# A change to a kernel

A Trainium2 kernel in raw Bass. Each change is traced through the code before it is run; then its result is given, and at the end why.

## The inputs

From the reference program:

~~~python
D_MODEL = 1024
BATCH = 1
SEQ = 256
DEPTH = 2
DEC_BATCH = 8
DEC_SEQ = 8
PAST_LEN = 256
PAGE_SIZE = 128
N_RET_LAYERS = DEPTH // 2
N_MOBA_LAYERS = DEPTH - N_RET_LAYERS
RET_HEADS = 4
RET_DK = D_MODEL // RET_HEADS
RET_DV = 2 * RET_DK
RET_VW = RET_HEADS * RET_DV
RET_CHUNK = 128
ROPE_BASE = 10000.0
MOBA_HEADS = 8
MOBA_HD = D_MODEL // MOBA_HEADS
MOBA_W = MOBA_HEADS * MOBA_HD
MOBA_BLOCK = 256
MOBA_TOPK = 3
MOBA_Q_BLOCK = 64
REL_BUCKETS = 32
REL_MAX_DIST = 128
EPS = 1e-6
kernel_name = "yoco_retention_moba_step"
_drawn_inputs = setup_inputs
def setup_inputs(seed: int = 0) -> dict:
    key = jax.random.key(seed)
    ks = jax.random.split(key, 20)
    n_pages = PAST_LEN // PAGE_SIZE
    n_used = DEC_BATCH * n_pages
    n_phys = n_used + n_used // 4
    def nrm(k, shape, scale):
        return jax.random.normal(k, shape, jnp.float32) * scale
    def gain(k, shape):
        return 1.0 + 0.02 * jax.random.normal(k, shape, jnp.float32)
    ret_in_w = 2 * RET_HEADS * RET_DK + 2 * RET_VW
    return {
        "x_prompt": nrm(ks[0], (BATCH, SEQ, D_MODEL), 1.0),
        "x_sample": nrm(ks[1], (DEC_BATCH, DEC_SEQ, D_MODEL), 1.0),
        "state_ret": nrm(ks[2], (N_RET_LAYERS, DEC_BATCH, RET_HEADS, RET_DK, RET_DV), RET_DK ** -0.5),
        "cache_k": nrm(ks[3], (n_phys, PAGE_SIZE, MOBA_HEADS, MOBA_HD), 1.0),
        "cache_v": nrm(ks[4], (n_phys, PAGE_SIZE, MOBA_HEADS, MOBA_HD), 1.0),
        "page_table": jax.random.permutation(ks[5], n_phys)[:n_used].reshape(DEC_BATCH, n_pages).astype(jnp.int32),
        "ret_norm_w": gain(ks[6], (N_RET_LAYERS, D_MODEL)),
        "ret_w_in": nrm(ks[7], (N_RET_LAYERS, D_MODEL, ret_in_w), D_MODEL ** -0.5),
        "ret_gn_w": gain(ks[8], (N_RET_LAYERS, RET_HEADS, RET_DV)),
        "ret_w_out": nrm(ks[9], (N_RET_LAYERS, RET_VW, D_MODEL), RET_VW ** -0.5),
        "kv_norm_w": gain(ks[10], (D_MODEL,)),
        "w_kv": nrm(ks[11], (D_MODEL, 2 * MOBA_W), D_MODEL ** -0.5),
        "k_norm_w": gain(ks[12], (MOBA_HD,)),
        "moba_norm_w": gain(ks[13], (N_MOBA_LAYERS, D_MODEL)),
        "moba_w_in": nrm(ks[14], (N_MOBA_LAYERS, D_MODEL, 2 * MOBA_W), D_MODEL ** -0.5),
        "q_norm_w": gain(ks[15], (N_MOBA_LAYERS, MOBA_HD)),
        "moba_w_out": nrm(ks[16], (N_MOBA_LAYERS, MOBA_W, D_MODEL), MOBA_W ** -0.5),
        "rel_bias": nrm(ks[17], (REL_BUCKETS, MOBA_HEADS), 0.5),
    }
def setup_inputs(seed=0):
    import zlib
    import numpy as np
    out = dict(_drawn_inputs(seed))
    spreads = {}
    factors = {'ret_gn_w': 5.472,
     'kv_norm_w': 2.907,
     'k_norm_w': 3.073,
     'moba_norm_w': 8.0,
     'q_norm_w': 8.0}
    for name, (base, spread) in spreads.items():
        noise = np.random.default_rng([zlib.crc32(name.encode()), seed]).standard_normal(out[name].shape)
        drawn = base * np.exp(spread * noise) if base else spread * noise
        out[name] = __import__('jax').numpy.asarray(drawn.astype(out[name].dtype))
    for name, factor in factors.items():
        out[name] = (out[name] * factor).astype(out[name].dtype)
    return out
~~~

## The kernel

This version passes the check below. Parts that the changes do not touch are left out, as marked.

~~~python
import math
from contextlib import ExitStack
import numpy as np
import concourse.bass as bass
from concourse import mybir
F32 = mybir.dt.float32
F32R = mybir.dt.float32r
I32 = mybir.dt.int32
ALU = mybir.AluOpType
ACT = mybir.ActivationFunctionType
AX = mybir.AxisListType
P = 128
D = 1024
KT = D // P
TP, TS = 256, 64
T = TP + TS
NSEQ, NEW = 8, 8
RH, DK, DV = 4, 256, 512
MH, HD = 8, 128
PAST, PAGE = 256, 128
NPG = PAST // PAGE
EPS = 1e-6
MASKED = -1e30
BUCKETS, MAX_DIST = 32, 128
CW = 2048
RAW = 3
NST = 8
NCP = 4
FAR = PAST + NEW - 1
LINE = 392
TOK = [(0, P), (P, P), (TP, TS)]
PAIRED = ("rv", "mk", "mv", "mo")
TILES = {"rq": 2, "rk": 2, "rv": 3, "rg": 2, "ro": 2, "mq": 2, "mk": 3, "mv": 3, "mg": 2, "mo": 3}
LOG_DECAY = [math.log1p(-(2.0 ** (-5 - h))) for h in range(RH)]
C_COS, C_SIN = 0, T
C_DS = 2 * T
C_QD = C_DS + RH * TS
C_KDP = C_QD + RH * TS
C_KDS = C_KDP + 2 * RH
C_SEL = C_KDS + RH
C_SB = C_SEL + TS
C_DT = C_SB
C_N = C_DT + RH * TP
def shape_constants():
    half = DK // 2
    inv = np.float32(10000.0) ** (-np.arange(half, dtype=np.float32) / half)
    pos = np.concatenate([np.arange(TP), PAST + np.tile(np.arange(NEW), NSEQ)]).astype(np.float32)
    ang = (pos[None, :] * inv[:, None].astype(np.float32)).astype(np.float32).astype(np.float64)
    lg = np.array(LOG_DECAY)
    scale = DK ** -0.5
# ... lines 51 to 77 left out
def kp_banks(n):
    return (6, 7) if n % 2 else (3, 4)
def sb_bank(pair):
    return (6, 3, 5, 5)[pair]
def tile_order(kind, a, b):
    return (2, 0, 1) if (kind, a, b) == ("mo", 1, 1) else tuple(range(TILES[kind]))
def make_schedule():
    chunks, steps, use, used = [], [], {}, [0] * 8
    def fill(bank, *key):
        use[(*key, bank)] = used[bank]
        used[bank] += 1
# ... lines 89 to 145 left out
    def states(h):
        return [[("XC", h, 0)], [("UP", h, 0)], [("UP", h, 1)], [("XC", h, 1)], [("UP", h, 2)], [("UP", h, 3)],
                [("FX", h), ("GNA", h), ("SG", h)], [("US", h)], [("SS", h)], [("SR", h), ("SM", h)]]
    for kt in range(KT):
# ... lines 150 to 160 left out
    def halves(g):
        return [(g[2 * n], g[2 * n + 1]) for n in range(len(g) // 2)]
    g = [[] for _ in range(32)]
    for at, step in ((0, ("XC", 3, 0)), (1, ("SH", 2)), (2, ("XC", 3, 1)), (4, ("FX", 3)), (4, ("GNA", 3)), (5, ("SG", 3)),
                     (6, ("SS", 3)), (8, ("SR", 3)), (9, ("SM", 3)), (11, ("SH", 3)), (13, ("UP", 3, 0)), (16, ("UP", 3, 1)),
                     (19, ("UP", 3, 2)), (22, ("UP", 3, 3)), (24, ("US", 3))):
# ... lines 167 to 180 left out
    for kt in range(KT + 1):
# ... lines 182 to 233 left out
def build(nc, a):
    chunks, steps, use = make_schedule()
    nchunks = len(chunks)
    ctx = ExitStack()
    with ctx:
        def sb(name, shape, dt=F32, stack=ctx):
            return stack.enter_context(nc.sbuf_tensor(name, shape, dt))
        def sem(name):
            return ctx.enter_context(nc.semaphore(name))
# ... lines 243 to 245 left out
        xT = sb("xT", [P, KT, T])
        xn_hi = sb("xn_hi", [P, KT, T + TS], F32R)
        xn_lo = sb("xn_lo", [P, KT, T], F32R)
# ... lines 249 to 253 left out
        wcols = sb("wcols", [P, 48])
        eps = sb("eps", [P, 2])
        rsb = sb("rsb", [P, T])
        rms = sb("rms", [P, 4])
        pages = sb("pages", [1, NSEQ * NPG], I32)
        W_RET, W_KV, W_MOBA, W_GN, W_Q = 0, 8, 16, 24, 40
        ret = ExitStack()
        def rb(name, shape, dt=F32):
            return sb(name, shape, dt, ret)
        st = rb("st", [P, NST, 2 * DV])
# ... lines 264 to 266 left out
        raw_qk = rb("raw_qk", [P, 2, 2, T])
# ... lines 268 to 281 left out
        gs = rb("gs", [P, 4, T])
# ... lines 283 to 294 left out
        def mb(name, shape, dt=F32):
            return sb(name, shape, dt, moba)
# ... lines 297 to 326 left out
        bank = [ctx.enter_context(nc.psum_tensor(f"bank{i}", [P, 512], F32)) for i in range(8)]
        v_rows = nc.dram_tensor("v_rows", (NSEQ, 4, NEW, DV), F32, kind="Internal").ap()
        k_rows = nc.dram_tensor("k_rows", (NSEQ, 4, NEW, DK), F32, kind="Internal").ap()
        one_line = nc.dram_tensor("bias_line", (MH, LINE), F32, kind="Internal").ap()
        scratch = nc.dram_tensor("bias_lines", (P, MH, LINE), F32, kind="Internal").ap()
        x_loaded = [sem(f"x_loaded{t}") for t in range(3)]
        eye_loaded, wrow_loaded, cst_loaded = sem("eye_loaded"), sem("wrow_loaded"), sem("cst_loaded")
        roots_done, diag_done, wcols_done = sem("roots_done"), sem("diag_done"), sem("wcols_done")
        first_w_loaded, silu_done = sem("first_w_loaded"), sem("silu_done")
# ... lines 336 to 342 left out
        x_hi_done, x_lo_done = sem("x_hi_done"), sem("x_lo_done")
# ... lines 344 to 374 left out
            def __init__(self, eng, s):
                self.eng, self.s, self.n = eng, s, 0
            def __call__(self, ins):
                ins.then_inc(self.s, 1)
                self.n += 1
            def wait(self):
                self.eng.wait_ge(self.s, self.n)
        def await_free(pe, b, *key):
            if use[(*key, b)]:
                pe.wait_ge(bank_read[b], use[(*key, b)])
        def await_full(eng, b, *key):
            eng.wait_ge(bank_full[b], use[(*key, b)] + 1)
        def await_read(eng, b, *key):
            eng.wait_ge(bank_read[b], use[(*key, b)] + 1)
        def await_lo(eng, c, n):
            if c == 0 and n >= 2:
                eng.wait_ge(first_lo_done, n - 1)
            else:
                eng.wait_ge(w_lo_done, 4 * c + n + 1 - (2 if c else 0))
        def await_ks(eng, n):
            if n < 0:
                return
            if n % 8 == 7:
                await_full(eng, 5, "PS", n // 8)
            else:
                eng.wait_ge(ks_done, n + 1 - (n + 1) // 8)
        def window(n, bb):
            return wide[:, n, 24 * bb:24 * bb + 32]
        def x_pieces(c):
            return KT // 2 if chunks[c][0] in PAIRED else KT
        hi_parts = [s for s in steps if s[0] in ("YA", "PG")]
        lo_parts = [s for s in steps if s[0] in ("YB", "PG")]
        def y_hi(*step):
            return 3 * KT + hi_parts.index(step) + 1
        def y_lo(*step):
            return 3 * KT + lo_parts.index(step) + 1
        def await_ret_over(eng):
            for s in range(RH * NSEQ - NST, RH * NSEQ):
                eng.wait_ge(st_stored[s % NST], 16 * (s // NST + 1))
            eng.wait_ge(fin_stored, 16 * RH)
            eng.wait_ge(y_lo_done, RH)
        def qz_at(d):
            flat = qz[:, 256 * d:256 * d + 272].rearrange("p (g x) -> p g x", x=136)
            return flat[:, :, 0:P].rearrange("p g (j m) -> p g j m", m=32)[:, :, :, 0:NEW]
        def y_now(h):
            return raw_qk.ap().rearrange("p a e t -> p (a e) t") if h == 2 else scr[:, 0:4, :]
        def y_parts(h):
            k0 = 4 * (h % 2)
            hi, lo = (ym_hi, ym_lo) if h < 2 else (xn_hi, xn_lo)
            return hi[:, k0:k0 + 4, 0:T], lo[:, k0:k0 + 4, :]
        def up_bank(b, d):
            return (6, 7, 3, 4)[2 * (b % 2) + d]
        def tile_use(kind, i):
            c = [k for k, x in enumerate(chunks) if x[0] == kind and (kind not in PAIRED or x[2])][i // TILES[kind]]
            return next((s[3], *s[:3]) for s in steps if s[:3] == ("TILE", c, i % TILES[kind]))
        def await_chunk_used(eng, c):
            if chunks[c][0] in PAIRED and chunks[c][2] == 0:
                eng.wait_ge(pair_half, sum(x[0] in PAIRED and x[2] == 0 for x in chunks[0:c + 1]))
            else:
                await_full(eng, *next((s[3], *s[:3]) for s in steps if s[:3] == ("TILE", c, TILES[chunks[c][0]] - 1)))
# ... lines 435 to 448 left out
        def chunk_view(buf, c, s):
            return buf[:, s, :].rearrange("p (k n) -> p k n", k=x_pieces(c))
# ... lines 451 to 453 left out
        def out_rows(name):
            p, s = a[f"{name}_prompt"], a[f"{name}_sample"]
            if name != "y":
                p, s = p.rearrange("b t h d -> b t (h d)"), s.rearrange("b t h d -> b t (h d)")
            return [p[0, 0:P], p[0, P:TP], s.rearrange("b t d -> (b t) d")]
# ... lines 459 to 461 left out
        def _(sp):
            n_stored = [0]
            skew = MH * LINE - 1
            def store(dst, src):
                sp.dma_start(dst, src).then_inc(stored, 16)
                n_stored[0] += 16
            def load_chunk(c):
                if c >= nchunks:
                    return
                if c >= RAW:
                    await_lo(sp, c - RAW, 1)
                    await_lo(sp, c - RAW, 3)
                to, src = chunk_view(w_raw, c, c % RAW), chunk_source(c)
                if c == 0:
                    sp.dma_start(to[:, 0:KT // 2], src[:, 0:KT // 2]).then_inc(first_w_loaded, 16)
                    to, src = to[:, KT // 2:KT], src[:, KT // 2:KT]
                sp.dma_start(to, src).then_inc(w_loaded[c % RAW], 16)
            def load_state(s):
                if s >= RH * NSEQ:
                    return
                if s >= NST:
                    sp.wait_ge(st_stored[s % NST], 16 * (s // NST))
                elif s < 3:
                    await_full(sp, KT - 1, "X", KT - 1)
                    sp.wait_ge(roots_done, 2)
                sp.dma_start(st[:, s % NST, :].rearrange("p (k e) -> p k e", k=2),
                             st_dram[s % NSEQ, s // NSEQ]).then_inc(st_loaded[s % NST], 16)
            def store_state(s):
                for d in range(2):
                    await_read(sp, up_bank(s, d), "UP", s // NSEQ, s % NSEQ // 2)
                sp.dma_start(st_out[s % NSEQ, s // NSEQ],
                             st[:, s % NST, :].rearrange("p (k e) -> p k e", k=2)).then_inc(st_stored[s % NST], 16)
            def load_pair(pair):
                load_state(2 * pair)
                load_state(2 * pair + 1)
            def store_pair(pair):
                store_state(2 * pair)
                store_state(2 * pair + 1)
            def load_page(n):
                m, vals = n % 16, n >= 16
                if n >= 16 + NCP:
                    sp.wait_ge(pv_done, n - 15 - NCP)
                elif n >= NCP:
                    await_full(sp, kp_banks(n - NCP)[1], "KP", n - NCP)
                page = sp.value_load(pages[0:1, m:m + 1], min_val=0, max_val=a["cache_k"].shape[0] - 1)
                src = a["cache_v"] if vals else a["cache_k"]
                sp.dma_start(cache[:, n % NCP, :], src[bass.ds(page, 1)].rearrange("o p h d -> p (o h d)"))\
                    .then_inc(cache_loaded[n % NCP], 16)
            for t, (c0, m) in enumerate(TOK):
                sp.dma_start(st[0:m, t, :], x_rows[t]).then_inc(x_loaded[t], 16)
                if t == 0:
                    sp.dma_start(eye[:, :], a["c_eye"]).then_inc(eye_loaded, 16)
            sp.wait_ge(x_loaded[0], 16)
            load_chunk(0)
            load_chunk(1)
            sp.dma_start(cst[:, :], a["c_ret"][:, 0:C_SB]).then_inc(cst_loaded, 16)
            sp.dma_start(dt[:, :], a["c_ret"][:, C_DT:C_DT + TP]).then_inc(dt_loaded, 16)
            sp.dma_start(hot[:, :], a["c_hot"]).then_inc(table_loaded, 16)
            sp.dma_start(relb[:, :], a["rel_bias"]).then_inc(table_loaded, 16)
            for step in steps:
                kind = step[0]
                if kind == "CHUNK":
                    c = step[1]
                    load_chunk(c + 2)
                    if c == 3:
                        await_read(sp, 6, "BT")
                        sp.dma_start(one_line, line[:, :]).then_inc(line_stored, 16)
                        sp.dma_start(pages[:, :], a["page_table"].rearrange("b n -> (b n)").rearrange("(o n) -> o n", o=1))\
# ... lines 530 to 540 left out
                elif kind == "KT":
# ... lines 542 to 545 left out
                    for term, src in enumerate((vs_hi, vs_lo, vs_hi, vs_lo)):
                        sp.dma_start(v_rows[:, term], src[:, :].bitcast(F32)).then_inc(v_rows_stored, 16)
                    if h:
                        load_pair(4 * h + 3)
                elif kind == "SC":
# ... lines 551 to 554 left out
                    for term, src in enumerate((ks_hi, ks_hi, ks_lo, ks_lo)):
                        sp.dma_start(k_rows[:, term], src[:, :].bitcast(F32)).then_inc(k_rows_stored, 16)
                    sp.wait_ge(v_rows_stored, 64 * (h + 1))
                    if h:
# ... lines 559 to 608 left out
                elif kind == "KX" and step[1] % 2 == 0:
                    p = step[1] // 2
                    for t, (c0, m) in enumerate(TOK):
                        await_read(sp, *tile_use("mk", 3 * p + t))
                        sp.dma_start(k_out[t][:, 512 * p:512 * p + 512], rows[0:m, t, :]).then_inc(rows_stored, 16)
                elif kind == "SN":
# ... lines 615 to 617 left out
                elif kind == "YA" and step[1] == 0:
                    for t in range(3):
                        await_read(sp, *tile_use("mv", 3 + t))
                    for t, (c0, m) in enumerate(TOK):
                        store(v_out[t], mvp[:, t, :] if t < 2 else mvs[0:TS, :])
                elif kind == "TILE" and chunks[step[1]][0] == "mo":
                    p, t = chunks[step[1]][1], step[2]
                    await_read(sp, *tile_use("mo", 3 * p + t))
                    sp.dma_start(y_out[t][:, 512 * p:512 * p + 512], rows[0:TOK[t][1], t, :]).then_inc(rows_stored, 16)
            for s in range(RH * NSEQ - NST, RH * NSEQ):
                sp.wait_ge(st_stored[s % NST], 16 * (s // NST + 1))
            sp.wait_ge(fin_stored, 16 * RH)
            sp.wait_ge(rows_stored, 4 * 48)
            sp.wait_ge(stored, n_stored[0])
        @block.tensor
        def _(pe):
            def close(mm, b):
                mm.then_inc(bank_full[b], 1)
            def project(step):
                c, i, b, k0, k1 = step[1:]
                kind, h, part = chunks[c]
                paired = kind in PAIRED
                base = KT // 2 * part if paired else 0
                whole = c + 1 if paired and part == 0 else c
                tiles = [(i, b)]
                if c == 0:
                    if i == 1:
                        return
                    tiles = [(0, b), (1, tile_use("rq", 1)[0])]
                    await_free(pe, *tile_use("rq", 1))
                if base + k0 == 0:
                    await_free(pe, b, "TILE", whole, i)
                hi, lo = chunk_view(w_hi, c, c % 2), chunk_view(w_lo, c, c % 2)
                x_hi, x_lo = xn_hi[:, :, 0:T], xn_lo
                if kind in ("mq", "mg") or (kind, h) == ("ro", 0):
                    x_hi, x_lo = ym_hi, ym_lo
                first = {"rq": 8, "mq": 16, "mk": 24}.get(kind) if h == 0 and i == 0 else None
                stacked = paired and i == 2
                if stacked and h == 0 and k0 == 0:
                    pe.wait_ge(stack_done, {"rv": 1, "mk": 2, "mv": 2, "mo": 3 + part}[kind])
                for wk in range(k0, k1):
                    k = base + wk
                    if i == tile_order(*chunks[c])[0] and paired:
                        await_lo(pe, c, wk)
                    elif i == 0 and not paired and k % 2 == 0:
                        await_lo(pe, c, k // 2)
# ... lines 664 to 670 left out
                    if first:
                        pe.wait_ge(x_lo_done, first - 8 + k + 1)
                    if kind == "mo" and h == 0 and i == 0:
                        pe.wait_ge(x_lo_done, y_lo("YB", k))
                    for n, (w, x) in enumerate(((hi, x_hi), (hi, x_lo), (lo, x_hi))):
                        flags = {"start": k == 0 and n == 0, "stop": k == KT - 1 and n == 2 and kind != "mo"}
# ... lines 677 to 696 left out
            for step in steps:
                kind = step[0]
                if kind == "X":
                    pe.wait_ge(eps_done, 1)
                    for n in range(5):
                        pe.matmul(bank[7][:, 0:TP], qz[:, 0:P], qz[:, 0:TP], start=True, stop=True)
                    pe.wait_ge(eye_loaded, 16)
                    for t, (c0, m) in enumerate(TOK):
                        pe.wait_ge(x_loaded[t], 16)
                        for kt in range(KT):
                            mm = pe.transpose(bank[kt][:, c0:c0 + m], st[0:m, t, P * kt:P * kt + P], ident[0:m, 0:m])
                            if t == 2 and kt == 3:
                                pe.wait_ge(wrow_loaded, 16 * 5)
                                mm = pe.transpose(bank[3][:, 384:425], wrow[:, :], ident[0:41, 0:41])
                            if t == 2 and kt < KT - 1:
                                close(mm, kt)
                    for n in range(12):
                        mm = pe.matmul(bank[7][:, 384:512], qz[:, 0:P], qz[:, 0:P], start=True, stop=True)
                    close(mm, 7)
                elif kind == "RP":
                    pe.wait_ge(diag_done, 1)
                    await_free(pe, 3, *step)
                    for t, (c0, m) in enumerate(TOK):
                        mm = pe.matmul(bank[3][:, c0:c0 + m], ones[0:m, :], diag[0:m, t, 0:m], start=True, stop=True)
                    close(mm, 3)
                elif kind == "NS":
                    kt = step[1]
                    if kt == 1:
                        await_free(pe, 5, "NORM", 1)
                    if kt < KT - 2:
                        pe.wait_ge(pair_sum_done, kt // 2 + 1)
                    else:
                        pe.wait_ge(sq_done, RH + kt + 1)
                    mm = pe.matmul(bank[5][:, 0:T], ones, scr[:, kt, :], start=kt == 1, stop=kt == KT - 1)
                    if kt == KT - 1:
# ... lines 732 to 753 left out
                elif kind == "OP":
                    h = step[1]
                    await_read(pe, 5, "SC", h)
                    for i in range(3 * h, 3 * h + 3):
                        await_read(pe, *tile_use("rv", i))
                    for e in range(4):
                        b = 6 + e // 2
# ... lines 761 to 947 left out
        def _(act):
            done = Steps(act, act_steps)
            def lower_half(dst, b):
                act.activation(dst, bank[b][TS:P, :], ACT.Copy).then_inc(half_done, 1)
            def split_hi(c, n):
                if c >= nchunks:
                    return
                if c == 0 and n == 0:
                    act.wait_ge(first_w_loaded, 16)
                elif n == (2 if c == 0 else 0):
                    act.wait_ge(w_loaded[c % RAW], 16 * (c // RAW + 1))
                    if c >= 2:
                        await_chunk_used(act, c - 2)
                part = slice(CW // 4 * n, CW // 4 * (n + 1))
                act.activation(w_hi[:, c % 2, part], w_raw[:, c % RAW, part], ACT.Copy).then_inc(w_hi_done, 1)
            for r0, name, n in ((W_RET, "ret_norm_w", 8), (W_KV, "kv_norm_w", 8), (W_MOBA, "moba_norm_w", 8),
                                (W_GN, "ret_gn_w", 16), (W_Q, "q_norm_w", 1)):
# ... lines 965 to 970 left out
            for step in steps:
# ... lines 972 to 981 left out
                elif kind == "W":
                    kt = step[1]
                    await_read(act, *tile_use("ro", KT + kt))
                    if kt == 0:
                        await_full(act, *tile_use("ro", KT - 1))
                    act.activation(ym_hi[:, kt, :], xT[:, kt, :], ACT.Copy, scale=wcols[:, W_MOBA + kt:W_MOBA + kt + 1])\
                        .then_inc(x_hi_done, 1)
                elif kind == "SQ":
                    kt = step[1]
                    await_read(act, *tile_use("ro", KT + kt))
                    if kt == 0:
                        act.wait_ge(y_lo_done, RH)
                    act.activation(scr[:, kt, :], xT[:, kt, :], ACT.Square).then_inc(sq_done, 1)
                elif kind == "RMS":
                    await_full(act, 5, "NORM", 1)
                    act.activation(rsb[:, :], bank[5][:, 0:T], ACT.Sqrt, bias=eps[:, 0:1], scale=1.0 / D)\
                        .then_inc(bank_read[5], 1)
                elif kind == "NB":
# ... lines 1000 to 1002 left out
                    if kt == 0:
                        await_full(act, *tile_use("ro", 2 * KT - 1))
                    act.wait_ge(unsplit_done, kt + 1)
                    act.activation(xn_hi[:, kt, 0:T], scr[:, kt, :], ACT.Copy).then_inc(x_hi_done, 1)
                elif kind == "ST":
                    n = step[1]
                    act.wait_ge(x_lo_done, (8, 24, y_lo("PG", 0), y_lo("PG", 1))[n])
                    if n:
                        await_full(act, *tile_use(*(("rv", 11), ("mv", 5), ("mv", 5))[n - 1]))
                    ks_at = slice(0, KT) if n < 2 else slice(4 * n - 8, 4 * n - 4)
                    act.activation(xn_hi[:, ks_at, T:T + TS], xn_lo[:, ks_at, TP:T].bitcast(F32), ACT.Copy).then_inc(stack_done, 1)
                elif kind == "ME":
                    head = step[1]
                    await_read(act, *tile_use("mq", head))
                    if head >= 2:
                        act.wait_ge(qs_done, head - 1)
                    act.activation(sqp[:, head % 2, :], ps[:, head % 2, 0:TP], ACT.Square)
                    act.activation(sqs[:, :, head, :], ps[:, head % 2, TP:T].rearrange("p (g m) -> p g m", g=2), ACT.Square)
                    if head == 0:
                        act.wait_ge(wide_cleared, 1)
                    act.activation(spread[:, 2 * head:2 * head + 2, :, :],
                                   ps[:, head % 2, TP:T].rearrange("p (g b t) -> p g b t", g=2, t=NEW), ACT.Copy,
                                   scale=wcols[:, W_Q:W_Q + 1])
                    act.activation(mqT[:, head, :], ps[:, head % 2, :], ACT.Copy, scale=wcols[:, W_Q:W_Q + 1])\
                        .then_inc(q_done, 1)
                elif kind == "X":
                    done(act.activation(rms[:, 3:4], eps[:, 0:1], ACT.Sqrt))
                    flat = scr.ap().rearrange("p k t -> p (k t)")
                    for t in range(2):
                        act.wait_ge(x_loaded[t], 16)
                        done(act.activation(flat[:, D * t:D * t + D], st[:, t, :], ACT.Square, accum_out=rms[:, t:t + 1]))
                elif kind == "NORM":
                    def scaled(kt):
                        w = wcols[:, W_RET + kt:W_RET + kt + 1]
                        if kt % 2:
                            await_read(act, kt, "X", kt)
                            act.activation(xn_hi[:, kt, 0:T], xT[:, kt, :], ACT.Copy, scale=w).then_inc(x_hi_done, 1)
                            return
                        await_full(act, kt, "X", kt)
                        act.activation(xT[:, kt, :], bank[kt][:, 0:T], ACT.Copy).then_inc(bank_read[kt], 1)
                        act.activation(xn_hi[:, kt, 0:T], bank[kt][:, 0:T], ACT.Copy, scale=w).then_inc(x_hi_done, 1)
                    act.wait_ge(wcols_done, 1)
                    scaled(0)
                    split_hi(0, 0)
                    scaled(1)
                    scaled(2)
                    split_hi(0, 1)
                    done.wait()
                    act.wait_ge(x_loaded[2], 16)
                    done(act.activation(flat[0:TS, 0:D], st[0:TS, 2, :], ACT.Square, accum_out=rms[0:TS, 2:3]))
                    scaled(3)
                    done.wait()
                    act.activation(rms[:, 0:2], rms[:, 0:2], ACT.Sqrt, bias=eps[:, 0:1], scale=1.0 / D).then_inc(roots_done, 1)
                    act.activation(rms[0:TS, 2:3], rms[0:TS, 2:3], ACT.Sqrt, bias=eps[0:TS, 0:1], scale=1.0 / D)\
                        .then_inc(roots_done, 1)
                    scaled(4)
                    split_hi(0, 2)
                    scaled(5)
                    scaled(6)
                    split_hi(0, 3)
                    scaled(7)
                elif kind == "TILE":
                    c, i, b = step[1:]
                    what, h, part = chunks[c]
                    if what in ("ro", "mq"):
                        continue
                    if what == "mo" and i == 1:
                        continue
                    if what == "mg":
                        g = 2 * h + i
                        await_read(act, b, *step[:3])
                        if g < 2:
                            act.wait_ge(rows_stored, 48 * 2)
                        else:
                            act.wait_ge(gate_done, g - 1)
                        act.activation(th[:, g % 2, :], scr[:, g, :], ACT.Tanh, scale=0.5).then_inc(tanh_done, 1)
                        continue
                    if what in ("rq", "rk"):
                        continue
                    await_full(act, b, *step[:3])
                    if what == "rv" and i < 2:
                        if h:
                            await_full(act, 4, "SF", h - 1)
                        else:
                            act.wait_ge(diag_done, 1)
                        act.activation(vp[:, i, :], bank[b][:, :], ACT.Copy, scale=rms[:, i:i + 1]).then_inc(bank_read[b], 1)
                    elif what == "rv":
                        if h:
                            await_full(act, 5, "OSI", h - 1)
                            act.wait_ge(vs_lo_done, h)
                        lower_half(vs[:, :], b)
                        if h:
                            act.wait_ge(v_rows_stored, 64 * h)
                        await_read(act, b, *step[:3])
                        act.activation(vs_hi[:, :], vs[:, :], ACT.Copy, scale=rms[0:TS, 2:3]).then_inc(vs_hi_done, 1)
                    elif what == "rg":
                        await_read(act, b, *step[:3])
                        act.activation(gs[:, 2 * part + i, :], gs[:, 2 * part + i, :], ACT.Silu).then_inc(silu_done, 1)
                    elif what == "mk":
                        m = TOK[i][1]
                        src = bank[b]
                        if i == 2:
                            src = rows[:, i, :]
                            if h:
                                act.wait_ge(rows_stored, 48)
                                await_full(act, 7, "KX", 1)
                            lower_half(rows[0:TS, i, :], b)
                            act.wait_ge(sum_done, h + 1)
                        act.activation(key_sq[0:m, :], src[0:m, :], ACT.Square).then_inc(key_sq_done, 1)
                        act.wait_ge(key_sum_done, nk + 1)
                        act.activation(kss[0:m, nk % 2, :], kss[0:m, nk % 2, :], ACT.Sqrt, bias=eps[0:m, 0:1], scale=1.0 / HD)\
                            .then_inc(kss_done, 1)
                        nk += 1
# ... lines 1116 to 1142 left out
                elif kind == "OP":
                    h = step[1]
                    if h == 0:
                        act.wait_ge(x_lo_done, KT)
                    elif h < RH - 1:
                        act.wait_ge(y_lo_done, h)
# ... lines 1149 to 1161 left out
                elif kind == "GNA":
                    h = step[1]
                    await_read(act, 5, "FX", h)
                    act.activation(scr[:, 4:8, :], scr[:, 0:4, :], ACT.Square).then_inc(sq_done, 1)
                elif kind == "SS":
                    h = step[1]
# ... lines 1168 to 1174 left out
                        await_full(act, *tile_use("rg", 15))
# ... lines 1176 to 1227 left out
                elif kind == "YA":
                    h = step[1]
                    if h == 0:
                        await_full(act, *tile_use("mv", 5))
                    act.wait_ge(yf_done, h + 1)
                    act.activation(xn_hi[:, h, 0:TP], yf[:, h % 2, :], ACT.Copy).then_inc(x_hi_done, 1)
                elif kind == "PG":
                    hs = slice(4 * step[1], 4 * step[1] + 4)
                    act.wait_ge(yfs_done, step[1] + 1)
                    await_full(act, *tile_use("mv", 5))
                    act.activation(xn_hi[:, hs, TP:T], yfs[:, hs, :], ACT.Copy).then_inc(x_hi_done, 1)
        @block.vector
        def _(dve):
            done = Steps(dve, dve_steps)
            def split_lo(c, n):
                if c >= nchunks:
                    return
                part = slice(CW // 4 * n, CW // 4 * (n + 1))
                dve.wait_ge(w_hi_done, 4 * c + n + 1)
                dve.tensor_tensor(w_lo[:, c % 2, part], w_raw[:, c % RAW, part], w_hi[:, c % 2, part].bitcast(F32),
                                  ALU.subtract).then_inc(w_lo_done, 1)
            def normed(kt, col, src):
                dve.scalar_tensor_tensor(scr[:, kt, :], src, wcols[:, col + kt:col + kt + 1], rsb[:, :],
                                         ALU.mult, ALU.mult).then_inc(unsplit_done, 1)
            def lower(kt):
                dve.wait_ge(x_hi_done, kt + 1)
                dve.tensor_tensor(xn_lo[:, kt, :], scr[:, kt, :], xn_hi[:, kt, 0:T].bitcast(F32), ALU.subtract)\
                    .then_inc(x_lo_done, 1)
            n_half = [0]
            def upper_half(dst, b):
                n_half[0] += 1
                dve.wait_ge(half_done, n_half[0])
                return dve.tensor_tensor(dst, bank[b][0:TS, :], dst, ALU.add)
            nk = 0
            for step in steps:
                kind = step[0]
                if kind == "WS":
                    split_lo(*step[1:])
                elif kind == "X":
                    await_full(dve, 3, "X", 3)
                    dve.tensor_copy(wcols[:, 0:41], bank[3][:, 384:425]).then_inc(wcols_done, 1)
                    dve.wait_ge(wcols_done, 1)
                elif kind == "NORM":
                    def keep(kt):
                        await_full(dve, kt, "X", kt)
                        dve.tensor_copy(xT[:, kt, :], bank[kt][:, 0:T]).then_inc(bank_read[kt], 1)
                    def scaled_lo(kt):
                        dve.wait_ge(x_hi_done, kt + 1)
                        dve.scalar_tensor_tensor(xn_lo[:, kt, :], xT[:, kt, :], wcols[:, W_RET + kt:W_RET + kt + 1],
                                                 xn_hi[:, kt, 0:T].bitcast(F32), ALU.mult, ALU.subtract).then_inc(x_lo_done, 1)
                    keep(1)
                    scaled_lo(0)
                    split_lo(0, 0)
                    keep(3)
                    scaled_lo(1)
                    scaled_lo(2)
                    split_lo(0, 1)
                    keep(5)
                    scaled_lo(3)
                    dve.wait_ge(roots_done, 2)
                    done(dve.reciprocal(rms[:, 0:2], rms[:, 0:2]))
                    done(dve.reciprocal(rms[0:TS, 2:3], rms[0:TS, 2:3]))
                    done.wait()
                    dve.wait_ge(eye_loaded, 16)
                    for t, (c0, m) in enumerate(TOK):
                        ins = dve.tensor_scalar(diag[0:m, t, 0:m], ident[0:m, 0:m], rms[0:m, t:t + 1], None, ALU.mult)
                    ins.then_inc(diag_done, 1)
                    keep(7)
                    for kt in range(4, KT):
                        scaled_lo(kt)
                elif kind == "RP":
                    await_full(dve, 3, *step)
                    dve.tensor_copy(rin[:, :], bank[3][:, 0:T]).then_inc(bank_read[3], 1)
                    await_read(dve, 3, *step)
                elif kind == "W":
                    kt = step[1]
                    dve.wait_ge(x_hi_done, KT + kt + 1)
                    dve.scalar_tensor_tensor(ym_lo[:, kt, :], xT[:, kt, :], wcols[:, W_MOBA + kt:W_MOBA + kt + 1],
                                             ym_hi[:, kt, :].bitcast(F32), ALU.mult, ALU.subtract).then_inc(x_lo_done, 1)
                elif kind == "RMS":
                    await_read(dve, 5, "NORM", 1)
                    done(dve.reciprocal(rsb[:, :], rsb[:, :]))
                    done.wait()
                elif kind == "NB":
                    kt = step[1]
                    if kt < KT:
                        normed(kt, W_KV, xT[:, kt, :])
                    if kt:
                        dve.wait_ge(x_hi_done, 2 * KT + kt)
                        dve.tensor_tensor(xn_lo[:, kt - 1, :], scr[:, kt - 1, :], xn_hi[:, kt - 1, 0:T].bitcast(F32),
                                          ALU.subtract).then_inc(x_lo_done, 1)
                elif kind == "ME":
                    head = step[1]
                    b = tile_use("mq", head)[0]
                    await_full(dve, *tile_use("mq", head))
                    if head >= 2:
                        dve.wait_ge(q_done, head - 1)
                    dve.tensor_tensor(ps[:, head % 2, :], bank[b][:, 0:T], rsb[:, :], ALU.mult).then_inc(bank_read[b], 1)
                elif kind == "TILE":
                    c, i, b = step[1:]
                    what, h, part = chunks[c]
                    if what == "ro":
                        n = 2 * part + i
                        await_full(dve, b, *step[:3])
                        if h:
                            await_read(dve, *tile_use("ro", n))
                        dve.tensor_tensor(xT[:, n, :], xT[:, n, :], bank[b][:, 0:T], ALU.add).then_inc(bank_read[b], 1)
                    elif what in ("rq", "rk"):
                        qk = int(what == "rk")
                        await_full(dve, b, *step[:3])
                        if h:
                            dve.wait_ge(rot_done, 2 * h - 1 + qk)
                        dve.tensor_tensor(raw_qk[:, qk, i, :], bank[b][:, 0:T], rin[:, :], ALU.mult).then_inc(bank_read[b], 1)
                    elif what == "rg":
                        await_full(dve, b, *step[:3])
                        if h == 0:
                            dve.wait_ge(line_stored, 16)
                        else:
                            dve.wait_ge(gated_done, h)
                        dve.tensor_tensor(gs[:, 2 * part + i, :], bank[b][:, 0:T], rin[:, :], ALU.mult).then_inc(bank_read[b], 1)
                    elif what == "rv" and i == 2:
                        upper_half(vs[:, :], b).then_inc(bank_read[b], 1)
                    elif what == "mv" and i == 2:
                        upper_half(mvs[0:TS, 512 * h:512 * h + 512], b).then_inc(bank_read[b], 1)
                    elif what == "mg":
                        await_full(dve, b, *step[:3])
                        dve.tensor_tensor(scr[:, 2 * h + i, :], bank[b][:, 0:T], rsb[:, :], ALU.mult).then_inc(bank_read[b], 1)
                    elif what == "mk":
                        m = TOK[i][1]
# ... lines 1357 to 1363 left out
                        if nk >= 2:
                            await_read(dve, *tile_use("mk", nk - 2))
                        dve.tensor_reduce(kss[0:m, nk % 2, :], key_sq[0:m, :].rearrange("p (h d) -> p h d", d=HD), AX.X, ALU.add)\
                            .then_inc(key_sum_done, 1)
                        dve.wait_ge(kss_done, nk + 1)
                        done(dve.reciprocal(kss[0:m, nk % 2, :], kss[0:m, nk % 2, :]))
                        done.wait()
                        if h:
                            dve.wait_ge(rows_stored, 48)
# ... lines 1373 to 1384 left out
                elif kind == "SC":
# ... lines 1386 to 1395 left out
                    dve.scalar_tensor_tensor(s2[:, :], bank[5][0:TS, TP + P:TP + P + TS], rms[0:TS, 2:3],
                                             cst[0:TS, C_DS + TS * h:C_DS + TS * h + TS], ALU.mult, ALU.mult).then_inc(bank_read[5], 1)
                elif kind == "UP":
                    h, pair = step[1:]
                    for q in range(4):
# ... lines 1401 to 1403 left out
                        dve.scalar_tensor_tensor(state, state, math.exp(NEW * LOG_DECAY[h]), bank[up_bank(b, d)][:, :],
                                                 ALU.mult, ALU.add).then_inc(bank_read[up_bank(b, d)], 1)
                elif kind == "FX":
                    await_full(dve, 5, *step)
                    new = scr[:, 0:4, TP:T]
                    dve.tensor_tensor(new, new, bank[5][:, 0:4 * TS].rearrange("p (e i) -> p e i", e=4), ALU.add)\
                        .then_inc(bank_read[5], 1)
                elif kind == "SR":
                    await_read(dve, 5, "SS", step[1])
                    done(dve.reciprocal(rsb[:, :], rsb[:, :]))
                    done.wait()
                elif kind == "GNA":
                    dve.wait_ge(sq_done, step[1] + 1)
                    done(dve.tensor_tensor(scr[:, 4:6, :], scr[:, 4:6, :], scr[:, 6:8, :], ALU.add))
                    done.wait()
                    dve.tensor_tensor(scr[:, 4, :], scr[:, 4, :], scr[:, 5, :], ALU.add).then_inc(sq_sum_done, 1)
                elif kind == "SG":
                    h = step[1]
                    dve.wait_ge(silu_done, 4 * h + 4)
                    dve.wait_ge(sq_done, h + 1)
                    for e in range(4):
                        w = wcols[:, W_GN + 4 * h + e:W_GN + 4 * h + e + 1]
                        ins = dve.scalar_tensor_tensor(scr[:, e, :], scr[:, e, :], w, gs[:, e, :], ALU.mult, ALU.mult)
                    ins.then_inc(gated_done, 1)
                elif kind == "SM":
                    dve.wait_ge(gated_done, step[1] + 1)
                    if step[1] == 2:
                        dve.wait_ge(rot_done, 2 * RH)
                    dve.tensor_tensor(y_now(step[1]), scr[:, 0:4, :],
                                      rsb[:, :].rearrange("p (o t) -> p o t", o=1).broadcast_to((P, 4, T)), ALU.mult)\
                        .then_inc(y_done, 1)
                elif kind == "SH":
                    h = step[1]
                    dve.wait_ge(y_hi_done, h + 1)
# ... lines 1438 to 1442 left out
                elif kind == "BT":
                    await_full(dve, 6, *step)
                    done(dve.memset(line[:, :], MASKED))
                    done.wait()
                    dve.tensor_copy(line[:, 0:FAR + 1], bank[6][0:MH, 0:FAR + 1]).then_inc(bank_read[6], 1)
                elif kind == "QR":
                    await_read(dve, 7, "QSS")
                    done(dve.reciprocal(rsq[:, :], rsq[:, :]))
                    done.wait()
                elif kind == "KP":
                    n = step[1]
# ... lines 1454 to 1468 left out
                elif kind == "SA":
# ... lines 1470 to 1488 left out
                    else:
                        done(ins)
                        done.wait()
                    dve.tensor_reduce(nmxs[:, p:p + 1], ps[:, p % 2, :], AX.X, ALU.max, negate=True).then_inc(sa_max, 1)
                elif kind == "SD":
# ... lines 1494 to 1623 left out
_OUTS = [("y_prompt", (1, TP, D)), ("y_sample", (NSEQ, NEW, D)),
# ... lines 1625 to 1627 left out
def kernel(**inputs):
# ... lines 1629 to 1634 left out
    for name, v in given.items():
        arrays[f"in_{name}"] = v
        aps[name] = nc.dram_tensor(f"in_{name}", v.shape, mybir.dt.from_np(v.dtype), kind="ExternalInput").ap()
    for name, shape in _OUTS:
        aps[name] = nc.dram_tensor(f"out_{name}", shape, F32, kind="ExternalOutput").ap()
# ... lines 1640 to 1643 left out
~~~

## The check

Each version is built for the chip and then run in the instruction-level simulator with its race detector on. The run must end, and the outputs must be finite and agree with the reference within bounds. A version can fail by a data race, a semaphore race, a deadlock, NaN or inf, wrong values, a read of memory that it has not written, or a refusal by the build. The simulator fills memory that was never written with NaN and refuses most reads of bytes that still belong to an earlier tile.

## Change 1, to the kernel above

~~~diff
--- before.py
+++ after.py
@@ -511,7 +511,7 @@
                 sp.dma_start(st[0:m, t, :], x_rows[t]).then_inc(x_loaded[t], 16)
                 if t == 0:
                     sp.dma_start(eye[:, :], a["c_eye"]).then_inc(eye_loaded, 16)
-            sp.wait_ge(x_loaded[0], 16)
+            sp.wait_ge(x_loaded[1], 16)
             load_chunk(0)
             load_chunk(1)
             sp.dma_start(cst[:, :], a["c_ret"][:, 0:C_SB]).then_inc(cst_loaded, 16)
@@ -645,6 +645,7 @@
                         return
                     tiles = [(0, b), (1, tile_use("rq", 1)[0])]
                     await_free(pe, *tile_use("rq", 1))
+                    pe.wait_ge(x_hi_done, 2)
                 if base + k0 == 0:
                     await_free(pe, b, "TILE", whole, i)
                 hi, lo = chunk_view(w_hi, c, c % 2), chunk_view(w_lo, c, c % 2)
@@ -710,7 +711,7 @@
                                 mm = pe.transpose(bank[3][:, 384:425], wrow[:, :], ident[0:41, 0:41])
                             if t == 2 and kt < KT - 1:
                                 close(mm, kt)
-                    for n in range(12):
+                    for n in range(4):
                         mm = pe.matmul(bank[7][:, 384:512], qz[:, 0:P], qz[:, 0:P], start=True, stop=True)
                     close(mm, 7)
                 elif kind == "RP":
@@ -1033,37 +1034,42 @@
                         done(act.activation(flat[:, D * t:D * t + D], st[:, t, :], ACT.Square, accum_out=rms[:, t:t + 1]))
                 elif kind == "NORM":
                     def scaled(kt):
-                        w = wcols[:, W_RET + kt:W_RET + kt + 1]
-                        if kt % 2:
-                            await_read(act, kt, "X", kt)
-                            act.activation(xn_hi[:, kt, 0:T], xT[:, kt, :], ACT.Copy, scale=w).then_inc(x_hi_done, 1)
-                            return
                         await_full(act, kt, "X", kt)
+                        act.activation(xn_hi[:, kt, 0:T], bank[kt][:, 0:T], ACT.Copy,
+                                       scale=wcols[:, W_RET + kt:W_RET + kt + 1]).then_inc(x_hi_done, 1)
+                    def keep(kt):
                         act.activation(xT[:, kt, :], bank[kt][:, 0:T], ACT.Copy).then_inc(bank_read[kt], 1)
-                        act.activation(xn_hi[:, kt, 0:T], bank[kt][:, 0:T], ACT.Copy, scale=w).then_inc(x_hi_done, 1)
+                    act.wait_ge(x_loaded[2], 16)
+                    flat = raw_qk.ap().rearrange("p a b t -> p (a b t)")
+                    done(act.activation(flat[0:TS, 0:D], st[0:TS, 2, :], ACT.Square, accum_out=rms[0:TS, 2:3]))
+                    done.wait()
+                    act.activation(rms[:, 0:2], rms[:, 0:2], ACT.Sqrt, bias=eps[:, 0:1], scale=1.0 / D).then_inc(roots_done, 1)
+                    act.activation(rms[0:TS, 2:3], rms[0:TS, 2:3], ACT.Sqrt, bias=eps[0:TS, 0:1], scale=1.0 / D)\
+                        .then_inc(roots_done, 1)
                     act.wait_ge(wcols_done, 1)
                     scaled(0)
                     split_hi(0, 0)
                     scaled(1)
                     scaled(2)
                     split_hi(0, 1)
-                    done.wait()
-                    act.wait_ge(x_loaded[2], 16)
-                    done(act.activation(flat[0:TS, 0:D], st[0:TS, 2, :], ACT.Square, accum_out=rms[0:TS, 2:3]))
                     scaled(3)
-                    done.wait()
-                    act.activation(rms[:, 0:2], rms[:, 0:2], ACT.Sqrt, bias=eps[:, 0:1], scale=1.0 / D).then_inc(roots_done, 1)
-                    act.activation(rms[0:TS, 2:3], rms[0:TS, 2:3], ACT.Sqrt, bias=eps[0:TS, 0:1], scale=1.0 / D)\
-                        .then_inc(roots_done, 1)
+                    split_hi(0, 2)
+                    keep(3)
                     scaled(4)
-                    split_hi(0, 2)
                     scaled(5)
+                    split_hi(0, 3)
                     scaled(6)
-                    split_hi(0, 3)
                     scaled(7)
+                    keep(2)
+                    for kt in range(4, KT):
+                        keep(kt)
                 elif kind == "TILE":
                     c, i, b = step[1:]
                     what, h, part = chunks[c]
+                    if what in ("rq", "ro") and i == 1 and (what == "ro" or h) and part == 0 and (what == "rq" or h == 0):
+                        last = h - 1 if what == "rq" else RH - 1
+                        await_read(act, *tile_use("rg", 4 * last + 3))
+                        act.activation(gs[:, 2:4, :], gs[:, 2:4, :], ACT.Silu).then_inc(silu_done, 1)
                     if what in ("ro", "mq"):
                         continue
                     if what == "mo" and i == 1:
@@ -1078,6 +1084,11 @@
                         act.activation(th[:, g % 2, :], scr[:, g, :], ACT.Tanh, scale=0.5).then_inc(tanh_done, 1)
                         continue
                     if what in ("rq", "rk"):
+                        continue
+                    if what == "rg":
+                        if part == 1 and i == 0:
+                            await_read(act, *tile_use("rg", 4 * h + 1))
+                            act.activation(gs[:, 0:2, :], gs[:, 0:2, :], ACT.Silu).then_inc(silu_done, 1)
                         continue
                     await_full(act, b, *step[:3])
                     if what == "rv" and i < 2:
@@ -1095,9 +1106,6 @@
                             act.wait_ge(v_rows_stored, 64 * h)
                         await_read(act, b, *step[:3])
                         act.activation(vs_hi[:, :], vs[:, :], ACT.Copy, scale=rms[0:TS, 2:3]).then_inc(vs_hi_done, 1)
-                    elif what == "rg":
-                        await_read(act, b, *step[:3])
-                        act.activation(gs[:, 2 * part + i, :], gs[:, 2 * part + i, :], ACT.Silu).then_inc(silu_done, 1)
                     elif what == "mk":
                         m = TOK[i][1]
                         src = bank[b]
@@ -1268,32 +1276,30 @@
                     dve.tensor_copy(wcols[:, 0:41], bank[3][:, 384:425]).then_inc(wcols_done, 1)
                     dve.wait_ge(wcols_done, 1)
                 elif kind == "NORM":
-                    def keep(kt):
+                    def scaled_lo(kt):
+                        dve.wait_ge(x_hi_done, kt + 1)
+                        src = xT[:, kt, :] if kt < 2 else bank[kt][:, 0:T]
+                        dve.scalar_tensor_tensor(xn_lo[:, kt, :], src, wcols[:, W_RET + kt:W_RET + kt + 1],
+                                                 xn_hi[:, kt, 0:T].bitcast(F32), ALU.mult, ALU.subtract).then_inc(x_lo_done, 1)
+                    for kt in range(2):
                         await_full(dve, kt, "X", kt)
                         dve.tensor_copy(xT[:, kt, :], bank[kt][:, 0:T]).then_inc(bank_read[kt], 1)
-                    def scaled_lo(kt):
-                        dve.wait_ge(x_hi_done, kt + 1)
-                        dve.scalar_tensor_tensor(xn_lo[:, kt, :], xT[:, kt, :], wcols[:, W_RET + kt:W_RET + kt + 1],
-                                                 xn_hi[:, kt, 0:T].bitcast(F32), ALU.mult, ALU.subtract).then_inc(x_lo_done, 1)
-                    keep(1)
-                    scaled_lo(0)
-                    split_lo(0, 0)
-                    keep(3)
-                    scaled_lo(1)
-                    scaled_lo(2)
-                    split_lo(0, 1)
-                    keep(5)
-                    scaled_lo(3)
                     dve.wait_ge(roots_done, 2)
                     done(dve.reciprocal(rms[:, 0:2], rms[:, 0:2]))
                     done(dve.reciprocal(rms[0:TS, 2:3], rms[0:TS, 2:3]))
+                    for kt in range(2):
+                        await_read(dve, kt, "X", kt)
+                    scaled_lo(0)
+                    split_lo(0, 0)
+                    scaled_lo(1)
                     done.wait()
                     dve.wait_ge(eye_loaded, 16)
                     for t, (c0, m) in enumerate(TOK):
                         ins = dve.tensor_scalar(diag[0:m, t, 0:m], ident[0:m, 0:m], rms[0:m, t:t + 1], None, ALU.mult)
                     ins.then_inc(diag_done, 1)
-                    keep(7)
-                    for kt in range(4, KT):
+                    scaled_lo(2)
+                    split_lo(0, 1)
+                    for kt in range(3, KT):
                         scaled_lo(kt)
                 elif kind == "RP":
                     await_full(dve, 3, *step)
@@ -1419,7 +1425,7 @@
                     dve.tensor_tensor(scr[:, 4, :], scr[:, 4, :], scr[:, 5, :], ALU.add).then_inc(sq_sum_done, 1)
                 elif kind == "SG":
                     h = step[1]
-                    dve.wait_ge(silu_done, 4 * h + 4)
+                    dve.wait_ge(silu_done, 2 * h + 2)
                     dve.wait_ge(sq_done, h + 1)
                     for e in range(4):
                         w = wcols[:, W_GN + 4 * h + e:W_GN + 4 * h + e + 1]
~~~

### Trace

1. Hunks in order.
- SP: the wait before `load_chunk(0)` moves from `x_loaded[0]` to `x_loaded[1]`.
- PE `project`, c == 0: adds `pe.wait_ge(x_hi_done, 2)`.
- PE "X": warm-up matmuls into `bank[7][:, 384:512]`, 12 become 4.
- ACT "NORM": `scaled(kt)` reads `bank[kt]` for every kt; new `keep(kt)` copies banks 3, 2, 4..7 to `xT` and increments `bank_read`; the sample Square moves to the front and writes into `raw_qk`; the roots move up.
- ACT "TILE": a Silu on `gs[:, 2:4, :]` at "rq" tiles (h > 0) and at one "ro" tile.
- ACT "TILE": a Silu on `gs[:, 0:2, :]` at "rg", part 1, i 0; the per-tile Silu is removed.
- DVE "NORM": copies banks 0, 1 to `xT`; `scaled_lo(kt)` reads `bank[kt]` for kt >= 2; reciprocals move up.
- DVE "SG": the `silu_done` target becomes `2 * h + 2`.

2. SP and warm-up. `x_loaded[1]` is incremented by the DMA for t = 1, issued just above on the same queue, so 16 is reached. `load_chunk` writes `w_raw`, which the x loads do not touch. With 4 matmuls `close(mm, 7)` still sits on the last one; the Trainium skill, "TensorE: Matmul & The Clock Gate", states that matmuls start and end in program order, so `bank_full[7]` still covers the transposes into bank 7.

3. The Square into `raw_qk`. `raw_qk` is `[P, 2, 2, T]`, 4 × 320 = 1280 columns flat, and `flat[0:TS, 0:D]` takes 1024, in bounds. Is it ordered against DVE's first `raw_qk[:, qk, i, :]` write? ACT's `done.wait()` completes the Square before the two Sqrt instructions that raise `roots_done`; DVE passes `dve.wait_ge(roots_done, 2)` in "NORM", ahead of its tiles. The same `done.wait()` counts the three "X" activations, so `rms[:, 0:2]` is complete before the Sqrt reads it. Both close.

4. `x_hi_done` counts. ACT runs `scaled(0)` to `scaled(7)` in order, one increment each, so value kt + 1 means `xn_hi[:, kt]` is written. `scaled_lo(kt)` waits for kt + 1, and PE's new wait for 2 is met after `scaled(1)`. Cycle check: `scaled` needs `bank_full[kt]` and `wcols_done`; `split_hi(0, n)` needs only DMA semaphores for c = 0; DVE's `split_lo(0, 0)` needs `w_hi_done` >= 1. No ACT instruction in "NORM" waits on DVE beyond `wcols_done`, which DVE raises in "X". No cycle here.

5. Banks 0 and 1 between ACT and DVE. Before the change an even bank was read by ACT alone and an odd bank by DVE alone, with ACT reading `xT` after `await_read`. Now ACT's `scaled(0)` does `await_full(act, 0, "X", 0)` and reads `bank[0][:, 0:T]`; DVE does `await_full(dve, 0, "X", 0)` and `dve.tensor_copy(xT[:, 0, :], bank[0][:, 0:T])`. What orders them? ACT also waits `wcols_done` >= 1, raised by DVE's "X" copy, which precedes the bank 0 copy on DVE. So `wcols_done` releases both readers at once. ACT has no wait on `bank_read[0]`; DVE waits on `x_hi_done` only later, in `scaled_lo(0)`. The same holds for bank 1. The Trainium skill, "PSUM — Partial Sum Buffer", states that any two engines on one bank and quadrant collide, a ScalarE read against a VectorE read included, and that colliding readers get wrong data. Both reads cover all 128 partitions. This pair is unordered: a PSUM bank conflict.

6. Banks 2 to 7 between ACT and DVE. DVE's `scaled_lo(3)` waits `x_hi_done` >= 4, raised by `scaled(3)`, and reads `bank[3][:, 0:T]`. ACT after `scaled(3)` runs `split_hi(0, 2)` and then `keep(3)`, which reads `bank[3][:, 0:T]` with no wait at all. `x_hi_done` orders DVE after `scaled(3)`, not after `keep(3)`, and ACT never waits on `x_lo_done` here. For kt = 7: `scaled(7)` raises 8, DVE reads bank 7, while ACT goes through `keep(2)`, `keep(4)` .. `keep(7)`. Six more unordered read pairs on one bank each.

7. Release of the banks to PE. `bank_read[kt]` gets one increment per "X" use, as before, but from one of two readers. For banks 0, 1 it comes from DVE's copy; ACT's `scaled(0)`, `scaled(1)` are covered for PE by the new `pe.wait_ge(x_hi_done, 2)` in `project`. For bank 3 it comes from ACT's `keep(3)`. Follow PE's "RP": `pe.wait_ge(diag_done, 1)`, `await_free(pe, 3, *step)`, then matmuls into `bank[3][:, c0:c0 + m]`, columns 0:128, 128:256, 256:320. On DVE `ins.then_inc(diag_done, 1)` comes before `scaled_lo(2)`, `split_lo(0, 1)` and `scaled_lo(3)`, so `diag_done` says nothing of DVE's read of bank 3, and `bank_read[3]` speaks only for ACT. PE's write and DVE's read of the same bytes are then unordered by the lines of "RP".

8. A limit on step 7. `project` holds `pe.wait_ge(x_lo_done, first - 8 + k + 1)` with first = 8 for chunk 0, so waits of 1..8; if the whole first "rq" tile precedes "RP" on PE, `x_lo_done` >= 4 would cover `scaled_lo(3)`. The position of "RP" is in left-out lines of `make_schedule`. The early placement of `keep(3)` and `diag_done` does not settle it, so this write-after-read stays possible, not certain.

9. First readers of `xT`. `xT[:, 2:8]` is now written by ACT's `keep`; DVE no longer reads it in "NORM" for kt >= 2. The next DVE access is the "ro" add, after DVE waits on later ACT increments such as `silu_done` and `sq_done`. `xT[:, 0:2]` is written by DVE and read by `scaled_lo` after `await_read(dve, kt, "X", kt)`, which closes the same-engine read-after-write.

10. Silu counts. Head 0: at "rg" part 1, i 0, ACT waits for `tile_use("rg", 1)` read and covers `gs[:, 0:2]`, count 1; at "rq" h = 1, i 1, part 0, it waits for `tile_use("rg", 3)` and covers `gs[:, 2:4]`, count 2. Head 3: count 7 at "rg", count 8 at "ro" h = 0, part 0, i 1, with `tile_use("rg", 15)`. "SG" waits 2, 4, 6, 8, which agrees. Tile 0 of each pair is read on DVE before tile 1, on one engine. Is there a cycle? For h < 3, "SG" h needs ACT to reach the "rq" tile of head h + 1, and that depends on the step order and the `part` value of "rq" chunks, both left out. DVE's next write of `gs` waits `gated_done` >= h, raised after "SG", hence after both Silu instructions. No fault shown.

11. Weighing. The unordered ACT and DVE reads of banks 0 and 1 (step 5) come first in time and lack an order on every schedule; step 6 repeats the fault on six more banks; the PE write into bank 3 against `scaled_lo(3)` follows as a possible true write-after-read. A deadlock through the Silu placement would come later and rests on left-out lines. The run is expected to stop on a data race, a PSUM bank conflict in "NORM".

Verdict before the run: it fails with a data race (chance of passing: 17 in 100).

### Result

The version failed with a data race.

~~~text
PsumBankConflict: PSUM bank conflict (core 0): DVE READ(bank0) and the earlier Activation READ(bank0) both use PSUM bank 0, partitions 0-31, and nothing orders them: the earlier instruction is Activation instruction #12 and engine DVE is only synchronized with Activation instructions through #0.
Prior Instruction I-4814 : ACT Activation wait:S[bank_full0]>=1 out=[dt.float32r@xn_hi_set:[[3072, 128], [1, 320]]] in=[dt.float32@bank0_set:[[512, 128], [1, 320]], 0, dt.float32@wcols_set:[[48, 128], [1, 1]], 0] func=ActivationFunctionType.Copy  update:S[x_hi_done]++1
Current Instruction I-5698 : DVE TensorCopy wait:S[bank_full0]>=1 out=[dt.float32@xT_set:[[2560, 128], [1, 320]]] in=[dt.float32@bank0_set:[[512, 128], [1, 320]]]  update:S[bank_read0]++1
~~~

## Trying a fix

Step 5 found this: Activation I-4814 is `scaled(0)`, DVE I-5698 the `xT` copy, both released by `bank_full0` >= 1, with DVE synchronized only through #0. `scaled(0)` and `scaled(1)` need `bank_read`; step 6's `keep(kt)` needs `x_lo_done` >= kt + 1, which also closes step 7.

~~~diff
--- before.py
+++ after.py
@@ -1035,8 +1035,11 @@
                 elif kind == "NORM":
                     def scaled(kt):
+                        if kt < 2:
+                            await_read(act, kt, "X", kt)
                         await_full(act, kt, "X", kt)
                         act.activation(xn_hi[:, kt, 0:T], bank[kt][:, 0:T], ACT.Copy,
                                        scale=wcols[:, W_RET + kt:W_RET + kt + 1]).then_inc(x_hi_done, 1)
                     def keep(kt):
+                        act.wait_ge(x_lo_done, kt + 1)
                         act.activation(xT[:, kt, :], bank[kt][:, 0:T], ACT.Copy).then_inc(bank_read[kt], 1)
                     act.wait_ge(x_loaded[2], 16)
~~~

DVE copies banks 0 and 1 before any wait on `roots_done`, so the wait in `scaled` forms no cycle. `scaled_lo(3)` needs only `x_hi_done` 4 and, before it, `w_hi_done` 2, both raised ahead of `keep(3)`; the last keeps follow `scaled(7)`. `bank_read` of banks 2 to 7 now covers both readers. The remaining risk is the Silu placement and left-out readers of `xT` or the banks, so a pass is likely but not sure. Chance of passing: 80 in 100.

The patched version passed the check.

The pass confirms that both waits leave no race and no deadlock in the simulator; the patched version was not run on a chip. The list of waits ahead of `scaled_lo(3)` was not complete: DVE also waits for `roots_done` 2, which ACT raises before `scaled(0)`, and for `eye_loaded`, which a DMA raises, so neither adds a cycle. The waits cure the fault and keep the change's reads from PSUM. They give up the overlap of the two first reads of banks 0 and 1, and `keep(3)` now holds `scaled(4)` behind `scaled_lo(3)`. No run tested either wait alone.

## Why change 1 failed

The rule comes from the Trainium skill, "PSUM — Partial Sum Buffer": two engines must not touch one bank and quadrant at once, two reads included.

In the original "NORM" step each bank had one reading engine: ACT took the even banks and DVE the odd ones, with ACT reading `xT` after `await_read`.

By the skill page, a chip raises `PSUM_COLLISION` (status 1004) and returns wrong data when the two reads overlap in time (not run).

The trace in hindsight. Step 5 decided it: it named the pair and the rule on two readers.

The run stopped at bank 0, so the faults of step 6, and the one of step 7 that step 8 calls possible, were not shown by a run. The added `act.wait_ge(x_lo_done, kt + 1)` orders both. Step 8 left the position of "RP" open, and the result does not settle it. Steps 9 and 10 rested in part on left-out lines. The patched version keeps the Silu placement and `2 * h + 2`, which settles the deadlock doubt of step 10 for the simulator run.

To carry over. When a raw Bass change gives a quadrant of a PSUM bank a second reading engine, check that a semaphore orders the two reads against each other, since a shared wait on the producer does not. Check also that the waits of TensorE before it reuses the bank cover both readers, by the increment that frees the bank or by a further semaphore.
